# A change to a kernel

A Trainium2 kernel in raw Bass. Each change is traced through the code before it is run; then its result is given, and at the end why.

## The inputs

From the reference program:

~~~python
D_MODEL = 1024
BATCH = 1
SEQ = 1024
DEPTH = 1
N_HEADS = 8
N_KV_HEADS = 2
HEAD_DIM = 64
ATTN_WIDTH = N_HEADS * HEAD_DIM
CONV_CH = D_MODEL - ATTN_WIDTH
N_IDX_HEADS = 8
IDX_DIM = 64
TOPK_MAX = 256
CONV_K = 31
D_FF = 4 * D_MODEL
ROPE_THETA = 500000.0
Q_BLOCK = 128
EPS = 1e-6
SPLITS = (ATTN_WIDTH, N_KV_HEADS * HEAD_DIM, N_KV_HEADS * HEAD_DIM,
          N_IDX_HEADS * IDX_DIM, IDX_DIM, N_IDX_HEADS, 2 * CONV_CH)
D_IN = ATTN_WIDTH + 4 * N_KV_HEADS * HEAD_DIM // 2 + N_IDX_HEADS * IDX_DIM + IDX_DIM + N_IDX_HEADS + 2 * CONV_CH
CHUNK = 64
MIX_WIDTH = D_MODEL
POOL_WIDTH = D_MODEL // 2
POOL_GROUPS = 4
POOL_GROUP_DIM = POOL_WIDTH // POOL_GROUPS
POOL_WINDOWS = (2, 4, 8, 16)
GDN_WIDTH = MIX_WIDTH - POOL_WIDTH
GDN_HEADS = 4
GDN_HEAD_DIM = GDN_WIDTH // GDN_HEADS
CONV_WIDTH = 4
D_FF_2 = 4 * D_MODEL
IN_WIDTH = POOL_WIDTH + 4 * GDN_WIDTH + 2 * GDN_HEADS
_drawn_inputs = setup_inputs
def setup_inputs(seed=0):
    out = dict(first_inputs(seed))
    for name, value in second_inputs(seed + 1).items():
        if name != "x":
            out[name + "_2"] = value
    return out
def setup_inputs(seed=0):
    import zlib
    import numpy as np
    out = dict(_drawn_inputs(seed))
    spreads = {}
    factors = {'b_ada': 3.071,
     'g_mix': 8.0,
     'conv_b': 30.944,
     'conv_norm_g': 23.09,
     'conv_norm_b': 43.07,
     'g_mlp': 5.419,
     'norm_mix_2': 3.5,
     'gdn_norm_2': 22.654,
     'norm_mlp_2': 11.621,
     'norm_final_2': 7.854,
     'pool_scale_2': 3.428}
    for name, (base, spread) in spreads.items():
        noise = np.random.default_rng([zlib.crc32(name.encode()), seed]).standard_normal(out[name].shape)
        drawn = base * np.exp(spread * noise) if base else spread * noise
        out[name] = __import__('jax').numpy.asarray(drawn.astype(out[name].dtype))
    for name, factor in factors.items():
        out[name] = (out[name] * factor).astype(out[name].dtype)
    return out
~~~

## The kernel

This version passes the check below. Parts that the changes do not touch are left out, as marked.

~~~python
import math
from contextlib import ExitStack
import numpy as np
import concourse.bass as bass
from concourse import mybir
ACT = mybir.ActivationFunctionType
ALU = mybir.AluOpType
F32 = mybir.dt.float32
F32R = mybir.dt.float32r
BF16 = mybir.dt.bfloat16
I32 = mybir.dt.int32
I16 = mybir.dt.int16
U16 = mybir.dt.uint16
S = 1024
# ... lines 15 to 37 left out
FREQ = [1.0, 0.1939227432012558, 0.03760603070259094, 0.007292664609849453, 0.0014142135623842478,
        0.00027424818836152554, 5.3182957344688475e-05, 1.0313385246263351e-05]
N_O1 = 19
# ... lines 41 to 47 left out
class Queue:
    def __init__(self, sem):
        self.sem = sem
        self.ops = []
        self.at = 0.0
        self.ends = []
    def put(self, fn, after, us=0.1):
        self.at = max(self.at, ended(after, self)) + us
        self.ops.append((fn, after))
        self.ends.append(self.at)
        return (self, len(self.ops) - 1)
class Slot:
    def __init__(self, sem):
        self.sem = sem
        self.n = 0
        self.ends = {}
class Buffers:
    def __init__(self, n):
        self.idle = list(range(n))
        self.last = [[] for _ in range(n)]
    def take(self):
        while not self.idle:
            yield lambda: self.idle
        k = min(self.idle, key=lambda k: ended(self.last[k]))
        self.idle.remove(k)
        return k
    def give(self, k, *last):
        self.last[k] = flat(last)
        self.idle.append(k)
def ended(after, q=None):
    return max([who.ends[n] + (0.22 if who is q else 0.13) for who, n in flat(after)], default=0.0)
def together(threads, fresh):
    live = []
    def step(n):
        t = live[n]
        try:
            t[2] = next(t[0])
        except StopIteration:
            live.remove(t)
    def start(t):
        if callable(t[2]):
            return -1.0 if t[2]() else math.inf
        q, after = t[2][0:2]
        return max(q.at, ended(after, q))
    def rank(t):
        return t[1] if callable(t[2]) or len(t[2]) < 3 else t[2][2]
    threads = list(threads)
    while threads or live:
        for g, r in threads:
            live.append([g, r, None])
            step(len(live) - 1)
        threads = fresh[:]
        fresh.clear()
        if threads or not live:
            continue
        starts = [start(t) for t in live]
        first = min(starts)
        assert first < math.inf
        step(min((rank(t), s, n) for n, (t, s) in enumerate(zip(live, starts)) if s <= first + 0.2)[2])
        threads += fresh
        fresh.clear()
# ... lines 109 to 118 left out
def program(nc, A, out, dump=None):
    ctx = ExitStack()
    with ctx:
        sem = lambda name: ctx.enter_context(nc.semaphore(name))
        PE, AC, DV, PO, SP = (Queue(sem(n)) for n in ("s_pe", "s_act", "s_dve", "s_pool", "s_sp"))
        base = (nc.sbuf_base + 31) // 32 * 32
        KB = 1024
        def at(name, kb, shape, dt=F32):
            return nc.alloc_sbuf_tensor_at(name, shape, dt, offset=base + int(kb * KB))
        ps = ctx.enter_context(nc.psum_tensor("ps", [128, 4096], F32))
        def size(a):
            return math.prod(a.shape[1:])
        def small_type(a):
            return a.dtype in (BF16, I16, U16)
        def ts(q, o, i, s1, s2, op0, op1, *after, acc=None):
            n = size(o)
            us = 0.06 + n * (0.0011 if q is PO or i.name == "ps" else 0.00055)
            if acc is not None:
                return q.put(lambda e: e.tensor_scalar(o, i, s1, s2, op0, op1, accum_out=acc), flat(after), us + 0.13)
            if op1 is None:
                return q.put(lambda e: e.tensor_scalar(o, i, s1, None, op0), flat(after), us)
            return q.put(lambda e: e.tensor_scalar(o, i, s1, s2, op0, op1), flat(after), us)
        def tt(q, o, a, b, op, *after):
            us = 0.06 + size(o) * (0.165 if op == ALU.pow else 0.00225 if q is PO else 0.00105)
            return q.put(lambda e: e.tensor_tensor(o, a, b, op), flat(after), us)
        def stt(q, o, a, s, b, op0, op1, *after):
            return q.put(lambda e: e.scalar_tensor_tensor(out=o, in0=a, scalar=s, in1=b, op0=op0, op1=op1), flat(after),
                         0.06 + 0.00105 * size(o))
        def ttr(q, o, a, b, init, op0, op1, acc, *after):
            return q.put(lambda e: e.tensor_tensor_reduce(o, a, b, 1.0, init, op0, op1, acc), flat(after), 0.1 + 0.00105 * size(o))
        def cp(q, o, i, *after):
            return q.put(lambda e: e.tensor_copy(o, i), flat(after), 0.06 + 0.00105 * size(o))
        def act(o, i, f, *after, **kw):
            us = 0.2 + 0.00075 * size(o) + (0.2 if "accum_out" in kw else 0.0)
            return AC.put(lambda e: e.activation(o, i, f, **kw), flat(after), us)
        def mm(o, w, x, start, stop, *after):
            us = max(size(x), 64) * (0.00042 if x.dtype == F32R else 0.00168)
            return PE.put(lambda e: e.matmul(o, w, x, start=start, stop=stop), flat(after), us)
        def tr(o, i, idn, *after):
            return PE.put(lambda e: e.transpose(o, i, idn), flat(after), 0.11)
# ... lines 159 to 165 stand in the diff
        def memset(q, o, v, *after):
            return q.put(lambda e: e.memset(o, v), flat(after), 0.06 + 0.0003 * size(o))
        def bank(b, n=1):
            return ps[:, 512 * b:512 * (b + n)]
        vec = at("vec", 0, [128, NVEC])
# ... lines 171 to 173 left out
        WRAW, WHL, HH, Z = 5, 13, 45, 109
# ... lines 175 to 192 left out
        d_vec, d_cst, d_c, d_pos = (Slot(sem(n)) for n in ("d_vec", "d_cst", "d_c", "d_pos"))
        d_x = [Slot(sem(f"d_x{i}")) for i in range(8)]
        d_ada = [Slot(sem(f"d_ada{i}")) for i in range(4)]
        d_raw = [Slot(sem(f"d_raw{i}")) for i in range(2)]
        d_out = Slot(sem("d_out"))
        pairs = Buffers(4)
        class Weights:
            def __init__(self):
                self.n = len(STREAM)
                self.loaded = []
                self.split = []
                self.freed = {}
                self.held = [None] * 4
                self.user = [None] * 4
                self.limit = 4
            def slot(self, i):
                if i < N_O1:
                    return i if i < 4 else (i - 4) % 2
                if N_P2 <= i < N_O2:
                    return (i - N_P2) % 2
                return (i - N_O1) % 4 if i < N_P2 else (i - N_O2) % 4
            def load(self, n):
                for i in range(len(self.loaded), min(n, self.limit)):
                    self.loaded.append(dma(raw[i % 2][:, :, :], A["w"][STREAM[i]], d_raw[i % 2],
                                           self.split[i - 2] if i >= 2 else None))
            def upto(self, n):
                for i in range(len(self.split), min(n, self.n)):
                    self.load(i + 1)
                    k = self.slot(i)
                    s, r = whl[k], raw[i % 2]
                    before = [self.held[k], self.freed[self.user[k]] if self.user[k] is not None else None]
                    self.user[k] = i
                    hi = act(s[:, 0], r[:, :, :], ACT.Copy, self.loaded[i], before)
                    lo = tt(PO, s[:, 1], r[:, :, :], s[:, 0].bitcast(F32), ALU.subtract, hi)
                    self.split.append([hi, lo])
                    self.load(i + 2)
            def get(self, i):
                s = whl[self.slot(i)]
                return s[:, 0], s[:, 1], self.split[i]
            def free(self, i, tok):
                self.freed[i] = tok
        W = Weights()
        def gemm_steps(o, w, x, kts, first, last, *after):
            hi, lo, split = w
            tok = None
            todo = []
            for wk, xk in kts:
                for wp, xp in ((hi, x[0]), (hi, x[1]), (lo, x[0])):
                    for half in range(2):
                        todo.append((wp[:, wk], xp[:, xk, 512 * half:512 * (half + 1)], half))
            for n, (wp, xp, half) in enumerate(todo):
                tok = mm(o[:, 512 * half:512 * (half + 1)], wp, xp, first and n < 2, last and n >= len(todo) - 2,
                         *([split, *after] if n == 0 else []))
                yield 0.216
            return tok
        def finish(steps):
            while True:
# ... lines 250 to 345 left out
        for i in range(8):
# ... lines 347 to 360 left out
            if i < 2:
                lo = stt(DV, Hlo[:, i, :], s[:, :], mod[:, i:i + 1], Hhi[:, i, :].bitcast(F32), ALU.add, ALU.subtract, hi)
            else:
                a = ts(PO, s[:, :], s[:, :], 1.0, mod[:, i:i + 1], ALU.mult, ALU.add, hi)
                lo = tt(PO, Hlo[:, i, :], s[:, :], Hhi[:, i, :].bitcast(F32), ALU.subtract, a)
# ... lines 366 to 369 left out
        W.limit = W.n
# ... lines 371 to 375 left out
        a0 = act(ang[:, :], posi[:, :], ACT.Copy, t_pos, t_cst, scale=c("freq"))
        a1 = ts(DV, rt[0][:, :], ang[:, :], 1.0 / (2 * math.pi), MAGIC, ALU.mult, ALU.add, a0, t_dg)
        a1 = ts(DV, rt[0][:, :], rt[0][:, :], MAGIC, None, ALU.subtract, None, a1)
        for k in (C1, C2, C3):
            a1 = stt(DV, ang[:, :], rt[0][:, :], -k, ang[:, :], ALU.mult, ALU.add, a1)
        a1 = ts(DV, ang[:, :], ang[:, :], LIM, -LIM, ALU.min, ALU.max, a1)
        t_sin = act(sinT[:, :], ang[:, :], ACT.Sin, a1, scale=c("sgn"))
        a2 = act(rt[1][:, :], ang[:, :], ACT.Abs, a1)
        a2 = ts(DV, rt[1][:, :], rt[1][:, :], -1.0, math.pi / 2, ALU.mult, ALU.add, a2)
        t_cos = act(cosT[:, :], rt[1][:, :], ACT.Sin, a2)
        qi = at("qi", Z, [128, 4, 768])
        KHi, KLi = (at(n, Z + 16 + 4 * i, [128, 1024], F32R) for i, n in enumerate(("KHi", "KLi")))
        acc = [at(f"acc{i}", Z + 24 + 4 * i, [128, 1024]) for i in range(2)]
        q = at("q", Z, [128, 4, 1024])
        KH = [at(f"KH{g}", Z + 16 + 8 * g, [128, 1024], F32R) for g in range(2)]
        KL = [at(f"KL{g}", Z + 20 + 8 * g, [128, 1024], F32R) for g in range(2)]
        glu = [at(f"glu{j}", Z + 32 + j * 4.125, [128, 1056]) for j in range(4)]
        W2 = WHL + 16
        yv = [at("y0", Z + 48.5, [128, 1024])] + [at(f"y{j}", Z + 32 + (j - 1) * 4.125, [128, 1024]) for j in (1, 2)] + [at("y3", W2 + 8, [128, 1024])]
        NKEY = 128 * 33
        hik = at("hik", Z + 52.5, [128, NKEY], I16)
# ... lines 397 to 402 stand in the diff
        signs_out = [at(f"so{i}", W2 + 8 + 2 * i, [128, 1024], BF16) for i in range(2)]
        PT = [at(f"PT{i}", W2 + 2 + 2 * i, [128, 4, 128]) for i in range(3)]
        early_P = [at(f"eP{i}", HH + 48 + i, [128, 256]) for i in range(3)]
# ... lines 406 to 413 stand in the diff
        t_first = [None] * 4
        def first_product(n, kt, m):
            part, x = ((0, Hhi), (1, Hhi), (0, Hlo))[m]
            for half in range(2):
                t_first[n] = mm(bank(2 * n + half), w4[n][part][:, kt], x[:, kt, 512 * half:512 * half + 512], kt == 0 and m == 0,
# ... lines 419 to 427 left out
        for n in range(4):
            W.free(n, t_first[n])
        pairs.idle.clear()
        xfree = t_h
        hold = []
        hold.append(t_first)
        def rope(o, src, t0, src_tok, *after, rows=128):
            n = 1024 - t0
            k = yield from rots.take()
            yield DV, [src_tok, t_cos, *after]
            w = rot[k][0:rows, 0:n]
            src = src[0:rows]
            a = DV.put(lambda e: e.stream_shuffle(w, src, SWAP), flat([src_tok, rots.last[k], hold]), 0.06 + 0.00105 * n)
            b = tt(DV, o, src, cosT[0:rows, t0:1024], ALU.mult, src_tok, t_cos, *after)
            s = tt(PO, w, w, sinT[0:rows, t0:1024], ALU.mult, a, t_sin)
            yield DV, [s]
# ... lines 444 to 478 stand in the diff
            yield AC, [t]
            a_tok[j] = act(glu[j][:, 32:], bank(2 * p, 2), ACT.Copy, t, xfree)
            pairs.give(p, a_tok[j])
        def gate(j, p, t):
            k = yield from rots.take()
            yield AC, [t]
            b = act(rot[k][:, :], bank(2 * p, 2), ACT.Sigmoid, t, rots.last[k], hold)
            pairs.give(p, b)
            yield DV, [b]
            glu_tok[j] = tt(DV, glu[j][:, 32:], glu[j][:, 32:], rot[k][:, :], ALU.mult, a_tok[j], b)
            rots.give(k, glu_tok[j])
# ... lines 490 to 493 left out
        def conv_products():
            for j in range(3):
                yield lambda: j in glu_tok
                for k in range(1, 31):
                    yield lambda: len(prods) < 2
                    r = yield from rots.take()
# ... lines 500 to 507 left out
        def conv_pool():
            for j in range(3):
# ... lines 510 to 512 left out
                a = ts(PO, y[:, :], glu[j][:, 2:1026], v("conv_w", 31 * j), v("conv_b", j), ALU.mult, ALU.add, after)
                for k in range(1, 31):
# ... lines 515 to 517 left out
                    a = tt(PO, y[:, :], y[:, :], rot[r][:, :], ALU.add, a, m)
                    rots.give(r, a)
                y_tok[j] = a
        def conv_dve():
            yield lambda: 3 in glu_tok and len(signs_done) == 2
            a, y = None, yv[3]
            for k in range(31):
                yield DV, [glu_tok[3]]
                src, w = glu[3][:, 2 + k:1026 + k], v("conv_w", 93 + k)
                if k == 0:
                    a = ts(DV, y[:, :], src, w, v("conv_b", 3), ALU.mult, ALU.add, glu_tok[3], pads, hold, signs_done)
                else:
                    a = stt(DV, y[:, :], src, w, y[:, :], ALU.mult, ALU.add, a)
            y_tok[3] = a
        def key(p, t):
# ... lines 533 to 550 stand in the diff
            p = yield from pairs.take()
            yield PE, [a]
            o = bank(2 * p, 2)
# ... lines 554 to 566 stand in the diff
                n += 4
                if then is key:
                    yield lambda: "scores" in done
                p = yield from pairs.take()
                W.upto(min(n + 2, N_O1))
                t = yield from paced(gemm_steps(bank(2 * p, 2), W.get(n), (Hhi, Hlo), [(k, k) for k in range(8)], True, True, free[p]))
                W.free(n, t)
                fresh.append((then(*arg, p, t), 1))
            done["proj"] = t
# ... lines 576 to 579 left out
        t_key, t_qs = {}, {}
        def split_high(k, src, sl, *after):
            return [act(QS[k][0:64, 0:8:2, :], src[0:64, :, sl], ACT.Copy, *after, qs_free[k]),
                    act(QS[k][64:128, 1:8:2, :], src[64:128, :, sl], ACT.Copy, *after, qs_free[k])]
        def split_low(k, src, sl, hi):
            s = QS[k]
            return hi + [tt(DV, s[64:128, 0:8:2, :], src[0:64, :, sl], s[0:64, 0:8:2, :].bitcast(F32), ALU.subtract, hi[0]),
# ... lines 587 to 602 left out
        def scores():
            yield lambda: len(t_qr) == 4 and t_ws
            qr = [t_qr[n] for n in range(4)]
            yield AC, qr
            t_qs[7] = split_high(1, qi, slice(640, 768), qr, xfree, t_cos, t_sin)
            yield DV, t_qs[7]
            t_qs[7] = split_low(1, qi, slice(640, 768), t_qs[7])
            for i in (7, 6, 5, 4, 3, 2):
                n = 128 * (i + 1)
                k = i % 2
                s = yield from accs.take()
                x = acc[s]
                wait = []
                def add(h, a, p):
                    yield DV, [a]
                    if h == 0:
                        t = ts(DV, x[:, 0:n], bank(2 * p, 2)[:, 0:n], ws[:, i - 2, 0:1], 0.0, ALU.mult, ALU.add, a, t_ws, accs.last[s])
                    else:
                        t = stt(DV, x[:, 0:n], bank(2 * p, 2)[:, 0:n], ws[:, i - 2, h:h + 1], x[:, 0:n], ALU.mult, ALU.add, a, sums_of[0])
                    sums_of[0] = t
                    pairs.give(p, t)
                sums_of = [None]
                for h in range(8):
                    p = yield from pairs.take()
                    yield PE, [t_qs[i], t_ki, free[p]]
                    o = bank(2 * p, 2)
                    for c0 in range(0, n, 512):
                        c1 = min(n, c0 + 512)
                        mm(o[:, c0:c1], QS[k][:, h, :], KHi[:, c0:c1], True, False, t_qs[i], t_ki, free[p])
                        m = mm(o[:, c0:c1], QS[k][:, h, :], KLi[:, c0:c1], False, True)
                    wait.append((h, act(o[:, 0:n], o[:, 0:n], ACT.Relu, m, scale=0.125), p))
                    sl = slice(128 * (i - 3), 128 * (i - 2))
                    if h == 1 and i > 2:
                        t_qs[i - 1] = split_high((i - 1) % 2, qi, sl, qr, xfree, t_cos, t_sin)
                    if len(wait) > 1:
                        yield from add(*wait.pop(0))
                    if h == 3 and i > 2:
                        t_qs[i - 1] = split_low((i - 1) % 2, qi, sl, t_qs[i - 1])
                qs_free[k] = [m]
                yield from add(*wait.pop(0))
                fresh.append((sortable(i, s, sums_of[0]), 1))
            done["scores"] = [qs_free[0], qs_free[1]]
        SIGNS, COUNTS = ((7,), (6,)), ((2, 3), (4, 5))
# ... lines 646 to 655 left out
        def select(tiles, signs):
# ... lines 657 to 723 left out
            t_l = ts(DV, part(lack), part(need), -1.0, None, ALU.mult, None, t_need)
            for i in tiles:
                n = 128 * (i + 1)
                r = yield from rots.take()
                yield DV, rots.last[r]
                e, s = (rot[r][:, 512 * k:512 * (k + 1)].bitcast(U16)[:, 0:n] for k in range(2))
                g = rot[r][:, 512:1024].bitcast(BF16)[:, 0:n]
                a = ts(DV, e, span(hik, i), col(PA, i), None, ALU.is_equal, None, tA, keys[i], rots.last[r], hold)
# ... lines 732 to 735 left out
                a = ts(DV, g, span(hik, i), col(PA, i), NEG, ALU.is_le, ALU.mult, b)
                a = stt(DV, g, span(lok, i), col(PB, i), g, ALU.is_le, ALU.mult, a)
                t_mb[i] = stt(DV, span(mb, i), e, 0.0, g, ALU.is_equal, ALU.mult, a)
                rots.give(r, t_mb[i])
        mx, nb, sums, rec = sm(8), sm(8), sm(16), sm(8)
        units = [(i, h) for i in range(8) for h in range(8)]
        t_mix = []
# ... lines 743 to 748 stand in the diff
            pt_bank = [free[Tp], free[Tp]]
            st, sf = {}, {}
# ... lines 751 to 757 stand in the diff
                i, h = units[u]
                n = 128 * (i + 1)
                p = yield from pairs.take()
                yield PE, [t_qs[i], t_k[h // 4], free[p]]
                o = bank(2 * p, 2)
                for c0 in range(0, n, 512):
                    c1 = min(n, c0 + 512)
                    mm(o[:, c0:c1], QS[i % 2][:, h, :], KH[h // 4][:, c0:c1], True, False, t_qs[i], t_k[h // 4], free[p])
                    t = mm(o[:, c0:c1], QS[i % 2][:, h, :], KL[h // 4][:, c0:c1], False, True)
# ... lines 767 to 769 left out
            def peak(u):
                i, h = units[u]
                n = 128 * (i + 1)
                P, Sm = (early_P, early_S) if i < 2 else (late_P, late_S)
# ... lines 774 to 777 left out
                m = c("causal")[:, 256 - n:256] if i < 2 else mb[:, koff[i]:koff[i] + n]
                s, pb = Sm[u % 2][:, 0:n], P[u % len(P)][:, 0:n]
                a = ttr(DV, s, bank(2 * p, 2)[:, 0:n], m, NEG, ALU.add, ALU.max, mx[:, h:h + 1],
                        t, t_cst if i < 2 else t_mb[i], sf.get(("Sm", u % 2, i < 2)), t_h_read)
# ... lines 782 to 788 stand in the diff
                st[u, "exp"] = e
            def turn(u, j0):
                i, h = units[u]
                P = early_P if i < 2 else late_P
                pb = P[u % len(P)]
# ... lines 794 to 798 left out
                for j in range(j0, j1):
                    t = tr(o[:, 128 * (j - j0):128 * (j - j0 + 1)], pb[:, 128 * j:128 * (j + 1)], ident, st[u, "exp"], pt_bank[g % 2])
                a = act(PT[g % 3][:, 0:j1 - j0, :], o[:, 0:128 * (j1 - j0)].rearrange("p (j c) -> p j c", c=128),
                        ACT.Copy, t, pt_free[g % 3], hold)
                pt_bank[g % 2] = [a]
                st[u, "pt", j0] = g, a
                sf["P", u % len(P), i < 2] = t
            def pv(u, j0):
# ... lines 807 to 810 left out
                rows = slice(64 * (h % 2), 64 * (h % 2) + 64)
# ... lines 812 to 822 left out
            def outputs(i, t):
# ... lines 824 to 827 left out
                a = DV.put(lambda e: e.reciprocal(rec, sums[:, k:k + 8]), [st[8 * i + h, "exp"] for h in range(8)])
                sf["rec", i % 2] = a
                wide, bc = rot[r][:, 0:512], rot[r][:, 512:1024]
                a = cp(DV, wide.rearrange("p (h d) -> p h d", d=64), rec.unsqueeze(2).to_broadcast([128, 8, 64]), a, rots.last[r], hold)
                p = yield from pairs.take()
# ... lines 833 to 836 left out
                yield AC, [m]
                a = act(bc, b, ACT.Copy, m, rots.last[r])
                pairs.give(p, a)
                yield DV, [a, t]
                a = tt(DV, o, o, bc, ALU.mult, a, t)
                rots.give(r, a)
                sl = slice(128 * i, 128 * i + 128)
                ov = o.rearrange("p (j c) -> p j c", c=128)
                yield AC, [a]
                hi = act(Hhi[:, 0:4, sl], ov, ACT.Copy, a, t_h_read)
                yield DV, [hi]
# ... lines 848 to 854 stand in the diff
            yield from qk(0)
            yield from peak(0)
            yield from qk(1)
            for u in range(64):
                i, h = units[u]
                if u + 1 < 64:
                    yield from peak(u + 1)
# ... lines 862 to 868 stand in the diff
                    low(i + 1)
                for j0 in (0, 4):
                    if j0 <= i:
                        yield from turn(u, j0)
# ... lines 873 to 876 left out
            done["att"] = [st[63, "qk"][1], st[63, "exp"], t_mix[-1], t_qs[7], pt_free, pt_bank, o_free, sf["Sm", 0, False], sf["Sm", 1, False],
                           [t_mb[i] for i in t_mb]]
            pairs.give(Op, o_free)
            pairs.give(Tp, pt_bank)
# ... lines 881 to 884 left out
        def conv_norm():
            yield lambda: "proj" in done and len(y_tok) == 4
            t_h_read = done["proj"]
# ... lines 888 to 898 left out
            for j in range(4):
                yield DV, [b]
                t.append(stt(DV, yv[j][:, :], o, -1.0 / 512, yv[j][:, :], ALU.mult, ALU.add, b, y_tok[j]))
                s = act(lsq[(j + 1) % 2][:, :] if j else lsum[:, :], yv[j][:, :], ACT.Square, t[j], t_h_read, t_cv.get(j - 2), b)
                if j:
                    yield DV, [s]
                    s = tt(DV, lsum[:, :], lsum[:, :], lsq[(j + 1) % 2][:, :], ALU.add, s, t_cv.get(j - 1))
# ... lines 906 to 913 left out
                t[j] = tt(DV, yv[j][:, :], yv[j][:, :], o, ALU.mult, a)
            pairs.give(p, t)
            for j in range(4):
                yield AC, [t[j]]
                t[j] = act(yv[j][:, :], yv[j][:, :], ACT.Silu, t[j], scale=v("conv_norm_g", j), bias=v("conv_norm_b", j))
                hi = act(Hhi[:, 4 + j, :], yv[j][:, :], ACT.Copy, t[j], t_cv[3], a)
                t_cv["hi", j] = hi
        together([(index_keys(0, t_first[0]), 1)] + [(query_turn(n, n + 1, t_first[n + 1]), 1) for n in range(3)] + [(projections(), 2), (scores(), 0), *((select(tiles, True), 0) for tiles in SIGNS),
                 (select(COUNTS[0], False), 2), (select(COUNTS[1], False), 3), (attention(), 2), (conv_products(), 1), (conv_pool(), 4), (conv_dve(), 5), (conv_norm(), 2)], fresh)
        t_att = done["att"]
        t_proj = done["proj"]
        for j in range(4):
            lo = tt(PO if j % 2 else DV, Hlo[:, 4 + j, :], yv[j][:, :], Hhi[:, 4 + j, :].bitcast(F32), ALU.subtract, t_cv["hi", j], t_att)
            t_mix.append([t_cv["hi", j], lo])
        conv_all = [y_tok[j] for j in range(4)]
        W.held[2] = [pt for pt in (t_att, jnk_free)]
        W.held[3] = [conv_all, t_mix, t_att]
        W.upto(N_O1 + 2)
        XT = at("XT", Z, [128, 8, 1024])
        t_xt = [dma(XT[:, i, :], A["x"][i], d_x[i], t_att if i >= 4 else t_qs[7]) for i in range(8)]
        ada = [at(f"adb{i}", Z + kb, [128, 1024]) for i, kb in enumerate((60.75, 64.75, 81, 85))]
        cs2 = at("cs2", Z + 93, [128, 1024])
        a = dma(cs2[:, :], A["c"].to_broadcast([128, 1024]), d_c, t_att, conv_all)
# ... lines 937 to 940 left out
        def modulations():
            loaded = 0
            for n, j in enumerate(mods):
                while loaded < min(32, n + (3 if n < 21 else 2)):
# ... lines 945 to 951 left out
        def square_sums(acc_, sq, *after):
            last = {0: [], 1: []}
# ... lines 954 to 971 left out
        def output(n0, t_in, ready, drain, halves):
            for hf in range(2):
                sl = slice(512 * hf, 512 * hf + 512)
                for i in range(8):
# ... lines 976 to 978 left out
                    hi, lo, split = W.get(n)
# ... lines 980 to 998 left out
        def norm1(hf):
# ... lines 1000 to 1003 left out
            for i in range(8):
# ... lines 1005 to 1012 left out
                if PO.at < DV.at:
                    a = ts(PO, s[:, :], s[:, :], 1.0, mod[:, 24 + i:25 + i], ALU.mult, ALU.add, hi)
                    lo = tt(PO, Hlo[:, i, sl], s[:, :], Hhi[:, i, sl].bitcast(F32), ALU.subtract, a)
                else:
                    yield DV, [hi]
                    lo = stt(DV, Hlo[:, i, sl], s[:, :], mod[:, 24 + i:25 + i], Hhi[:, i, sl].bitcast(F32), ALU.add, ALU.subtract, hi, t_half[hf])
# ... lines 1019 to 1025 left out
        def mlp(n0, t_in, start, t_res, scale, drain, cap, by_half):
# ... lines 1027 to 1036 left out
            def up(f, p, hf):
                n = chunk["up", f // 2] + f % 2
                hi, lo, split = W.get(n)
# ... lines 1040 to 1049 left out
            def hidden(f, p, t):
# ... lines 1051 to 1065 left out
                if DV.at < PO.at - 1.0:
                    yield DV, [hi]
                    lo = tt(DV, Ulo[u][:, :], r[:, :], Uhi[u][:, :].bitcast(F32), ALU.subtract, hi)
                else:
                    lo = tt(PO, Ulo[u][:, :], r[:, :], Uhi[u][:, :].bitcast(F32), ALU.subtract, hi)
                r_free[f] = lo
                u_tok[f] = [hi, lo]
            def down(g):
# ... lines 1074 to 1077 left out
                for sl in HALVES if g == 15 and by_half else (slice(0, 1024),):
                    for d in range(8):
# ... lines 1080 to 1083 left out
                        for j in range(2):
                            hi, lo, split = ws_[j]
# ... lines 1086 to 1121 left out
        def main1():
            yield from output(N_O1, t_in1, lambda i: 16 + i in t_mod, drain1, t_half)
# ... lines 1124 to 1138 left out
        d_sp = [Slot(sem(f"d_sp{i}")) for i in range(8)]
        t_in2, t_spill, sq_tok, t_gg = [], [], [], []
        def next_rows(d, a):
            if not t_gg:
                old = [t_x1[0, 1], t_h2[1][7], t_mod[47]]
# ... lines 1144 to 1146 left out
            lo = stt(DV, Hlo[:, d, :], XT[:, d, :], gg[:, d:d + 1], Hhi[:, d, :].bitcast(F32), ALU.mult, ALU.subtract, hi)
# ... lines 1148 to 1161 left out
        (_, KN), (_, KTp), (_, QT), (_, VN), (QD2, QD) = (
            heads4(n, 8 * i) for i, n in enumerate(("KN", "KTp", "QT", "VN", "QD")))
# ... lines 1164 to 1179 left out
        d_cst2, d_wpool = Slot(sem("d_cst2")), Slot(sem("d_wpool"))
# ... lines 1181 to 1204 left out
        def inv_norm(h, src, sq, scale, bias, *after):
            r = rn[rn_n[0] % 4]
            old = rn_free[rn_n[0] % 4]
# ... lines 1208 to 1218 left out
        def prep_natural(kind, h):
            def go():
                src, dst = (KTp[h], KN[h]) if kind == "k" else (QT[h], QD[h])
                o, old, s = job_banks()
# ... lines 1223 to 1231 left out
        def prep_turn(kind, h):
            def go():
                src, dst = (KN[h], KTp[h]) if kind == "k" else (QD[h], QT[h])
                o, old, s = job_banks()
# ... lines 1236 to 1242 left out
        def prep_decayed(h):
            def go():
                o, old, s = job_banks()
# ... lines 1246 to 1250 left out
        def prep_value(h):
            def go():
                o, old, s = job_banks()
# ... lines 1254 to 1259 left out
        def gates():
            o, old, s = job_banks()
# ... lines 1262 to 1285 left out
        def cumulate():
            o, old, s = job_banks()
# ... lines 1288 to 1301 left out
        SILUZ = [at(f"siluz{j}", Z + 4 * j, [128, 1024]) for j in range(4)]
# ... lines 1303 to 1305 left out
        def pool(g):
# ... lines 1307 to 1311 left out
            for s in range(g + 1):
                dst = padd[s % 2]
# ... lines 1314 to 1323 left out
            def product():
                o, old, s = job_banks()
# ... lines 1326 to 1334 left out
        def norms2():
            o, old, s = job_banks()
# ... lines 1337 to 1398 left out
        def delta(p):
            heads = (2 * p, 2 * p + 1)
            pend = []
            def rest_of(it, h, g, gc, t_d, t_qk):
                DT = scr[0] if it % 2 == 0 else scr[2]
# ... lines 1404 to 1416 left out
            for h in heads:
                for g in range(2):
                    DT = scr[0] if it % 2 == 0 else scr[2]
# ... lines 1420 to 1463 left out
            for g in range(2):
                sl = slice(4 * g, 4 * g + 4)
                S_ = []
                for i, h in enumerate(heads):
                    La, Lb, Qf = sets[i]
                    N = KTp[h][:, sl, :]
                    old = [lt[i], tok["DT", 0], tok["DT", 1], tok["gmt"]] if i == 0 else [lt[i], r, q]
# ... lines 1471 to 1518 left out
            t_v, t_S, t_o, t_read = [bf[4]], [bf[5]], [bf[6]], {}
# ... lines 1520 to 1583 left out
        def gate_out(h):
            o, old, s = job_banks()
# ... lines 1586 to 1589 left out
            lo = tt(PO, Hlo[:, 4 + h, :], SILUZ[h][:, :], Hhi[:, 4 + h, :].bitcast(F32), ALU.subtract, hi)
# ... lines 1591 to 1609 left out
        for g in range(4):
            hi = act(Hhi[:, g, :], pout[g][:, :], ACT.Copy, tok["pout", g], tok["gemm"])
            lo = tt(PO, Hlo[:, g, :], pout[g][:, :], Hhi[:, g, :].bitcast(F32), ALU.subtract, hi)
# ... lines 1613 to 1615 left out
        d_xt = [Slot(sem(f"d_xt{i}")) for i in range(8)]
        rbc = at("rbc", Z + 84, [128, 1024])
        o, old, s = job_banks()
# ... lines 1619 to 1627 left out
        W.held[2] = W.held[3] = [pair_end[1], tok["scr"], tok["gemm"], [tok["pout", g] for g in range(4)], tok["xread"]]
# ... lines 1629 to 1641 left out
        def split4(hf):
            sl = HALVES[hf]
            for i in range(8):
# ... lines 1645 to 1648 left out
                lo = stt(DV, Hlo[:, i, sl], XT[:, i, sl], v("norm_mlp_2", i), Hhi[:, i, sl].bitcast(F32), ALU.mult, ALU.subtract, hi)
# ... lines 1650 to 1692 left out
        for dst, ap in tail:
            last = [(q, len(q.ops) - 1) for q in (PE, AC, DV, PO) if q.ops]
            dma(dst, ap, d_out, last)
        needed = {}
        for q in queues:
            for _, after in q.ops:
                for who, n in after:
                    if isinstance(who, Queue):
                        needed.setdefault(who.sem.name, set()).add(n)
        rank = {k: {n: r + 1 for r, n in enumerate(sorted(s))} for k, s in needed.items()}
        def emit(q, e):
            seen = {}
            mine = rank.get(q.sem.name, {})
            for n, (fn, after) in enumerate(q.ops):
                for who, m in after:
                    val = rank[who.sem.name][m] if isinstance(who, Queue) else m
                    if seen.get(who.sem.name, 0) < val:
                        e.wait_ge(who.sem, val)
                        seen[who.sem.name] = val
                ins = fn(e)
                if n in mine:
                    ins.then_inc(q.sem, 1)
        with nc.Block() as block:
            @block.sync
            def _(e):
                emit(SP, e)
                e.wait_ge(d_out.sem, d_out.n)
            @block.tensor
            def _(e):
                emit(PE, e)
            @block.scalar
            def _(e):
                emit(AC, e)
            @block.vector
            def _(e):
                emit(DV, e)
            @block.gpsimd
            def _(e):
                emit(PO, e)
def constants():
    k = np.zeros((128, NCST), np.float32)
    def put(name, a):
        at, n = CST[name]
        k[:, at:at + n] = a
# ... lines 1737 to 1745 stand in the diff
    put("after", i > j)
    put("future", np.where(j < i, NEG, 0.0))
    put("m64", (i // 64 == j // 64) & (i % 64 < 32) & (j % 64 >= 32))
    put("m128", (i < 64) & (j >= 64))
    put("block", i // 32 == j // 32)
    put("strict", j[:, 0:32] > i % 32)
    put("eye", j[:, 0:32] == i % 32)
    put("count", 1.0 / (1.0 + j[:, 0:16]) + 0.0 * i)
    return k
def layout(inp):
    g = {n: np.asarray(a) for n, a in inp.items()}
    f = np.float32
    def cols(a):
        return np.ascontiguousarray(a.reshape(-1, 128).T)
    parts = []
    for name in VEC:
        a = g[name]
        a = a[0] if a.ndim > 1 else a
        if name in ("conv_w", "conv_w_2"):
            taps, ch = a.shape
            parts.append(a.T.reshape(ch // 128, 128, taps).transpose(1, 0, 2).reshape(128, -1))
        elif name in ("a_log_2", "dt_bias_2"):
            parts.append(np.broadcast_to(a[None, :], (128, 4)))
        else:
            parts.append(cols(a))
    vec = np.ascontiguousarray(np.concatenate(parts, 1))
    def up(w):
        k, n = w.shape
# ... lines 1774 to 1780 stand in the diff
    def mlp(wu, wd):
        u, d = up(wu), wd.reshape(32, 128, 8, 128)
        out = []
        for k in range(17):
            if k < 16:
# ... lines 1786 to 1788 left out
        return np.concatenate(out, 0)
    w2 = g["w_in_2"][0]
    cols2 = {"p": 0, "q": 512, "k": 1024, "v": 1536, "z": 2048}
    w2 = [np.concatenate([w2[:, 2560:2568], np.zeros((1024, 120), f)], 1) if n == "ab" else
          w2[:, cols2[n[0]] + 128 * int(n[1]):cols2[n[0]] + 128 * int(n[1]) + 128] for n in ORDER2]
    chunks = [up(w1), up(g["w_out"][0]), mlp(g["w_up"][0], g["w_down"][0]), up(np.concatenate(w2, 1)),
              up(g["w_out_2"][0]), mlp(g["w_up_2"][0], g["w_down_2"][0])]
    w = np.ascontiguousarray(np.concatenate(chunks, 0))
    return {
        "x": np.ascontiguousarray(g["x"][0].T).reshape(8, 128, 1024),
        "c": np.ascontiguousarray(g["c"]).reshape(1, 1024),
        "pos": np.ascontiguousarray(g["positions"]).reshape(1, 1024),
# ... lines 1801 to 1818 left out
~~~

## The check

Each version is built for the chip and then run in the instruction-level simulator with its race detector on. The run must end, and the outputs must be finite and agree with the reference within bounds. A version can fail by a data race, a semaphore race, a deadlock, NaN or inf, wrong values, a read of memory that it has not written, or a refusal by the build. The simulator fills memory that was never written with NaN and refuses most reads of bytes that still belong to an earlier tile. The race detector takes semaphore waits and drains, with what follows from them, as order. Queue order serves between TensorE's matmuls and transposes, except in the row-tile case below; on another engine it does not order a compute instruction's write after an earlier compute instruction's read, whatever the distance. It also counts as data races, when nothing orders them, two engines on one PSUM bank and 32-partition quadrant, reads included; two matmuls from different row tiles of one tiling mode into one bank and quadrant; and two Pool instructions in which different Q7 cores both read or both write the same 16 partitions, the cores being counted from each operand's start partition. A wait on an engine's compute instruction covers its earlier compute instructions. Most reads of SBUF or PSUM bytes last written under another tensor's name are refused, padding included.

## Change 1, to the kernel above

~~~diff
--- before.py
+++ after.py
@@ -159,7 +159,7 @@
         def dma(o, i, slot, *after):
             slot.n += 16
             t = SP.put(lambda e: e.dma_start(o, i).then_inc(slot.sem, 16), flat(after), 0.45)
-            bus[0] = max(bus[0], SP.ends[t[1]]) + 128 * size(o) * 4 / 3.5e5
+            bus[0] = max(bus[0], SP.ends[t[1]]) + math.prod(o.shape) * 4 / 3.5e5
             slot.ends[slot.n] = bus[0] + 2.0
             return (slot, slot.n)
         bus = [0.0]
@@ -397,6 +397,7 @@
         mb = at("mb", Z + 52.5, [128, NKEY], BF16)
         lok = at("lok", Z + 60.75, [128, NKEY], U16)
         V = at("V", Z + 69, [128, 8, 128])
+        park = at("park", Z + 69, [128, 1024])
         QS = [at(f"QS{i}", Z + 73 + 4 * i, [128, 8, 128], F32R) for i in range(2)]
         rot = [at("rot0", Z + 89, [128, 1024]), at("rot1", Z + 93, [128, 1024]), at("rot2", W2 + 12, [128, 1024])]
         jnk = [at("jnk0", Z + 97, [128, 896], U16), at("jnk1", W2, [128, 1024], U16)]
@@ -406,8 +407,10 @@
         early_S = [at(f"eS{i}", HH + 52 + i, [128, 256]) for i in range(2)]
         late_P = [at(f"P{i}", Z + 81 + 4 * i, [128, 1024]) for i in range(2)]
         late_S = [at(f"Sm{i}", HH + 54 + 4 * i, [128, 1024]) for i in range(2)]
-        SWAP = [(p + 8) % 16 if p < 16 else p for p in range(32)]
+        SWAP = [(p + 8) % 16 + p // 16 * 16 for p in range(32)]
         rots, accs = Buffers(3), Buffers(2)
+        d_rot = [Slot(sem(f"d_rot{i}")) for i in range(3)]
+        d_ki, d_park, d_k = Slot(sem("d_ki")), Slot(sem("d_park")), Slot(sem("d_k"))
         rots.last[0] = rots.last[1] = [t_cos, t_sin]
         fresh = []
         w4 = [W.get(n) for n in range(4)]
@@ -444,35 +447,57 @@
             r = tt(DV, o, o, w, ALU.add, s, b)
             rots.give(k, r)
             return r, b
-        t_qr, t_ki, t_ws, glu_tok, t_k, t_v, t_q, done = {}, [], [], {}, [], [], [], {}
+        t_qr, t_ki, t_ws, t_park, glu_tok, t_k, t_v, t_q, done = {}, [], [], [], {}, [], [], {}, {}
+        def queries(n, dst, tokens, p, t, *after):
+            w = dst.shape[2]
+            k = yield from rots.take()
+            src, o = bank(2 * p, 2)[:, 1024 - w:1024], rot[k][:, 0:w]
+            if n == 0:
+                a, rd = yield from rope(o, src, 1024 - w, t, rots.last[k], hold)
+            else:
+                yield AC, [t, rots.last[k]]
+                a = rd = act(o, src, ACT.Copy, t, rots.last[k], hold)
+            pairs.give(p, rd)
+            yield SP, [a]
+            for h in range(8):
+                r = 64 * (h % 2) + 16 * n
+                a = dma(dst[r:r + 16, h // 2, :], o[16 * h:16 * h + 16, :], d_rot[k], a, after)
+            rots.give(k, a)
+            tokens[n] = a
         def query_turn(n, p, t):
-            t_qr[n], rd = yield from rope(qi[:, n, :], bank(2 * p, 2)[:, 256:1024], 256, t, xfree)
-            pairs.give(p, rd)
+            yield from queries(n, qi, t_qr, p, t, xfree)
         wif, kr = acc
         small_1 = small_at[0]
         ws = sm(48).rearrange("p (i h) -> p i h", h=8)
         def index_keys(p, t):
+            k = yield from rots.take()
             yield AC, [t]
             t_wif = act(wif[:, :], bank(2 * p, 2), ACT.Copy, t, xfree)
-            pairs.give(p, t_wif)
-            r, rd = yield from rope(kr[0:64, :], wif[:, :], 0, t_wif, xfree, rows=64)
-            hi0 = act(KHi[0:64, :], kr[0:64, :], ACT.Copy, r, xfree)
-            hi1 = act(KHi[64:128, :], kr[0:64, :], ACT.Copy, r, xfree)
-            yield DV, [hi0]
-            lo0 = tt(DV, KLi[0:64, :], kr[0:64, :], KHi[0:64, :].bitcast(F32), ALU.subtract, hi0, xfree)
-            lo1 = tt(DV, KLi[64:128, :], kr[0:64, :], KHi[0:64, :].bitcast(F32), ALU.subtract, hi0, xfree)
-            t_ki.extend([hi0, hi1, lo0, lo1])
+            r, rd = yield from rope(kr[0:64, :], bank(2 * p, 2), 0, t, xfree, rows=64)
+            pairs.give(p, t_wif, rd)
+            kf = rot[k]
+            yield SP, [r]
+            for b in (0, 64):
+                dma(kf[b:b + 16, :], kr[0:16, :], d_ki, r, rots.last[k], hold)
+                a = dma(kf[b + 16:b + 64, :], wif[64:112, :], d_ki, t_wif)
+            t_park.append(dma(park[0:32, :], kr[16:48, :], d_park, r, xfree))
+            yield AC, [a]
+            hi = act(KHi[:, :], kf[:, :], ACT.Copy, a, xfree)
+            yield DV, [hi]
+            lo = tt(DV, KLi[:, :], kf[:, :], KHi[:, :].bitcast(F32), ALU.subtract, hi)
+            rots.give(k, lo)
+            t_ki.extend([hi, lo])
             p = yield from pairs.take()
             yield PE, [t_wif]
             for i in range(2, 8):
                 a = tr(bank(2 * p, 2)[:, 128 * (i - 2):128 * (i - 1)], wif[:, 128 * i:128 * (i + 1)], ident, t_wif, free[p])
             yield DV, [a]
-            t_ws.append(ts(DV, ws, bank(2 * p, 2)[:, 0:768].rearrange("p (i c) -> p i c", c=128)[:, :, 64:72],
+            t_ws.append(ts(DV, ws, bank(2 * p, 2)[:, 0:768].rearrange("p (i c) -> p i c", c=128)[:, :, 48:56],
                            8 ** -0.5, None, ALU.mult, None, a))
             pairs.give(p, t_ws[0])
             accs.idle.clear()
             for k in range(2):
-                accs.give(k, t_ws, t_ki)
+                accs.give(k, t_ws, t_ki, t_park)
         pads = [memset(PO, glu[j][:, 0:32], 0.0, xfree) for j in range(4)]
         a_tok = {}
         def gate_input(j, p, t):
@@ -533,18 +558,22 @@
             yield lambda: "scores" in done and len(t_key) == 6
             kf = q[:, 3, :]
             old = [done["scores"], [t_key[i] for i in t_key]]
-            r, rd = yield from rope(kf, bank(2 * p, 2), 0, t, old)
-            pairs.give(p, rd)
+            yield AC, [t]
+            a = act(kf, bank(2 * p, 2), ACT.Copy, t, old)
+            pairs.give(p, a)
+            yield SP, [a]
             for g in range(2):
-                mine, other = slice(64 * g, 64 * g + 64), slice(64 - 64 * g, 128 - 64 * g)
-                a = act(KH[g][mine, :], kf[mine, :], ACT.Copy, r, old)
-                b = act(KH[g][other, :], kf[mine, :], ACT.Copy, r, old)
+                for b in (0, 64):
+                    dma(q[b:b + 16, g, :], park[16 * g:16 * g + 16, :], d_k, t_park, old)
+                    d = dma(q[b + 16:b + 64, g, :], kf[64 * g:64 * g + 48, :], d_k, a)
+            t_park.append(d)
+            for g in range(2):
+                yield AC, [d]
+                a = act(KH[g][:, :], q[:, g, :], ACT.Copy, d, old)
                 yield DV, [a]
-                d = tt(DV, KL[g][mine, :], kf[mine, :], KH[g][mine, :].bitcast(F32), ALU.subtract, a, old)
-                e = tt(DV, KL[g][other, :], kf[mine, :], KH[g][mine, :].bitcast(F32), ALU.subtract, a, old)
-                t_k.append([a, b, d, e])
+                t_k.append([a, tt(DV, KL[g][:, :], q[:, g, :], KH[g][:, :].bitcast(F32), ALU.subtract, a, old)])
         def value(p, t):
-            yield lambda: "scores" in done and len(t_key) == 6
+            yield lambda: "scores" in done and len(t_key) == 6 and len(t_park) == 2
             yield AC, [t]
             a = act(q[:, 2, :], bank(2 * p, 2), ACT.Copy, t, done["scores"], [t_key[i] for i in t_key])
             pairs.give(p, a)
@@ -554,13 +583,11 @@
             for b in range(8):
                 t = tr(o[:, 128 * b:128 * (b + 1)], q[:, 2, 128 * b:128 * (b + 1)], ident, a, free[p])
             yield AC, [t]
-            t_v.append(act(V[:, :, :], o.rearrange("p (b c) -> p b c", c=128), ACT.Copy, t, xfree))
+            t_v.append(act(V[:, :, :], o.rearrange("p (b c) -> p b c", c=128), ACT.Copy, t, t_park))
             pairs.give(p, t_v[0])
         def query(n, p, t):
             yield lambda: len(t_k) == 2 and t_v
-            r, rd = yield from rope(q[:, n, :], bank(2 * p, 2), 0, t, t_k, t_v)
-            pairs.give(p, rd)
-            t_q.append(r)
+            yield from queries(n, q, t_q, p, t, t_k, t_v)
         def projections():
             todo = ([query_turn, 3], *([f, j] for j in range(4) for f in (gate_input, gate)), [key], [value], *([query, n] for n in range(4)))
             for n, (then, *arg) in enumerate(todo):
@@ -743,6 +770,7 @@
         def attention():
             yield lambda: "proj" in done and len(t_q) == 4
             t_h_read = done["proj"]
+            all_q = [t_q[n] for n in range(4)]
             Op = yield from pairs.take()
             Tp = yield from pairs.take()
             o_free = [free[Op], free[Op]]
@@ -751,7 +779,7 @@
             pt_n = [0]
             pt_free = [None] * 3
             def high(i):
-                t_qs[i] = split_high(i % 2, q, slice(128 * i, 128 * i + 128), t_q)
+                t_qs[i] = split_high(i % 2, q, slice(128 * i, 128 * i + 128), all_q)
             def low(i):
                 t_qs[i] = split_low(i % 2, q, slice(128 * i, 128 * i + 128), t_qs[i])
             def qk(u):
@@ -782,7 +810,7 @@
                 pairs.give(p, a)
                 b = ts(DV, nb[:, h:h + 1], mx[:, h:h + 1], -0.125, None, ALU.mult, None, a, sf.get(("nb", h)))
                 k = 8 * (i % 2) + h
-                e = act(pb, s, ACT.Exp, b, sf.get(("P", u % len(P), i < 2)), t_h_read, t_q, t_cos, t_sin, sf.get(("rec", i % 2)),
+                e = act(pb, s, ACT.Exp, b, sf.get(("P", u % len(P), i < 2)), t_h_read, all_q, t_cos, t_sin, sf.get(("rec", i % 2)),
                         scale=0.125, bias=nb[:, h:h + 1], accum_out=sums[:, k:k + 1])
                 sf["Sm", u % 2, i < 2] = e
                 sf["nb", h] = e
@@ -848,7 +876,7 @@
                 lo = tt(DV, Hlo[:, 0:4, sl], ov, Hhi[:, 0:4, sl].bitcast(F32), ALU.subtract, hi, t_h_read)
                 o_free[i % 2] = [lo]
                 t_mix.append([hi, lo])
-            yield AC, [t_q]
+            yield AC, all_q
             high(0)
             yield DV, [t_qs[0]]
             low(0)
@@ -862,7 +890,7 @@
                 if u + 2 < 64:
                     yield from qk(u + 2)
                 if h == 1 and i < 7:
-                    yield AC, [t_q]
+                    yield AC, all_q
                     high(i + 1)
                 if h == 3 and i < 7:
                     yield DV, [t_qs[i + 1]]
@@ -1737,9 +1765,8 @@
     p = np.arange(128)
     put("ident", np.eye(128))
     put("causal", np.concatenate([np.zeros((128, 128)), np.where(p[None, :] <= p[:, None], 0.0, NEG)], 1))
-    r = p % 64
-    put("freq", np.where(r < 16, np.array(FREQ, np.float32)[r % 8], 0.0)[:, None])
-    put("sgn", np.where(r < 8, -1.0, 1.0)[:, None])
+    put("freq", np.array(FREQ, np.float32)[p % 8][:, None])
+    put("sgn", np.where(p % 16 < 8, -1.0, 1.0)[:, None])
     i, j = p[:, None], p[None, :]
     put("upto", i <= j)
     put("mid", (i <= j) * 1.0 - (i <= 63))
@@ -1774,7 +1801,12 @@
         return w.reshape(8, 128, n // 128, 128).transpose(2, 1, 0, 3)
     w1 = g["w_in"][0]
     qc, kc, vc, qic = w1[:, 0:512], w1[:, 512:640], w1[:, 640:768], w1[:, 768:1280]
-    kiw = np.concatenate([w1[:, 1280:1352], np.zeros((1024, 56), f)], 1)
+    z = lambda n: np.zeros((1024, n), f)
+    kic = w1[:, 1280:1344]
+    kiw = np.concatenate([kic[:, 0:16], kc[:, 0:16], kc[:, 64:80], w1[:, 1344:1352], z(8), kic[:, 16:64], z(16)], 1)
+    kc = np.concatenate([kc[:, 16:64], z(16), kc[:, 80:128], z(16)], 1)
+    by_features = lambda w: w.reshape(1024, 8, 4, 16).transpose(0, 2, 1, 3).reshape(1024, 512)
+    qc, qic = by_features(qc), by_features(qic)
     cu = w1[:, 1352:2376]
     cu = np.concatenate([cu[:, 128 * j + o:128 * j + o + 128] for j in range(4) for o in (0, 512)], 1)
     w1 = np.concatenate([kiw, qic, cu, kc, vc, qc], 1)
~~~

### Trace

1. The diff, hunk by hunk.
   - `dma`: the cost model counts `math.prod(o.shape)`; planning only.
   - `park` at Z+69, 4 KiB, over the bytes of `V`.
   - `SWAP` now rotates both halves of 32 partitions; new slots `d_rot[0..2]`, `d_ki`, `d_park`, `d_k`.
   - `queries` is new: rot buffer, then eight DMAs into `qi` or `q`; `query_turn` uses it.
   - `index_keys`: takes a rot, ropes from PSUM rather than `wif`, fills `kf` and `park` by DMA; weight columns move from 64:72 to 48:56.
   - `key`: ACT copy to `q[:,3]`, eight DMAs into `q[:,0:2]`, then `KH`/`KL`.
   - `value`: waits for `t_park`; `query` uses `queries`.
   - `attention`: `t_q` becomes a dict, read through `all_q`.
   - `constants`: `freq` and `sgn` of period 8 and 16; `layout`: columns of `w1` reordered.

2. Layout values. `by_features` turns columns into (group, head, 16), so tile n holds features 16n..16n+15 of head h at rows 16h. `queries` sends rows 16h:16h+16 to row 64*(h%2)+16n of tile h//2. Head 0, n=0 goes to row 0 of tile 0; head 5, n=2 to row 96 of tile 2; head 7, n=3 to rows 112:128 of tile 3. `split_high` reads rows 0:64 as even heads and 64:128 as odd ones: agreement. Only n=0 is rotated, and its 128 rows have period 16, which fits `SWAP`, `freq` and `sgn`.

3. `kiw`: 16+16+16+8+8 = 64 columns, then 48, then 16, in all 128. Weights sit at 48:56, matching the new slice. `kf` rows 0:16 and 64:80 come from `kr[0:16]`, rows 16:64 and 80:128 from `wif[64:112]`; every row is written. `park[0:32]` takes `kr[16:48]`, both key heads. In `key`, `park[16g:16g+16]` plus `kf[64g:64g+48]` fill both halves of `q[:,g]`; the zero columns of `kc` are skipped. Values close.

4. Could a DMA semaphore be met by the wrong increments? The Trainium skill's DMA page says two DMAs in flight on one semaphore make an intermediate count unreliable. `d_ki` has four DMAs and is awaited only at 64; `d_k` has eight, awaited only at 128, the last `d`. `d_park` has one. In `queries` each DMA carries the previous `a`, so `d_rot[k]` climbs 16, 32, ... 128 with one in flight; the next user of that rot waits on `rots.last[k]`. Closed.

5. Aliases. `accs.give(k, t_ws, t_ki, t_park)` keeps `acc` from overwriting `wif` and `kr` before the park and key DMAs end. `V` is written after `t_park`, and `value` waits for `len(t_park) == 2`, so the `park` reads in `d_k` are complete. `query` waits on `t_k` and `t_v`, covering readers of `q[:,0:2]`, `q[:,3]` and `q[:,2]`. `park` is written and read under its own name, after `r`, which follows `t_cos`, `t_sin` and `xfree`.

6. Can rots run out? Start order: `index_keys` takes rot2 (its `last` is empty, so it ends at 0.0). `query_turn(0)` takes another and its `rope` takes the third in the same step. `query_turn(1)` and `(2)` wait. `index_keys` then needs a second rot inside `rope`, which `query_turn(0)` gives back at `rots.give(k, r)`. No cycle in the start. Some lines of the convolution threads are left out, so their holds are not judged.

7. PSUM in `index_keys`. The lines are `t_wif = act(wif[:, :], bank(2 * p, 2), ACT.Copy, t, xfree)` and the new `r, rd = yield from rope(kr[0:64, :], bank(2 * p, 2), 0, t, xfree, rows=64)`. With p=0 these are banks 0 and 1. ACT reads all 128 partitions. In `rope`, DVE's `stream_shuffle` reads rows 0:64 of the same banks, as does `tt(DV, o, src, cosT...)`. Is DVE held behind the ACT copy? The removed call passed `wif` and `t_wif` as `src_tok`; the new one passes `t`, the TensorE token.

8. The shuffle's waits are `[src_tok, rots.last[k], hold]`. `src_tok` is `t_first[0]` and `hold` is `t_first`: TensorE tokens that do not depend on `t_wif`. The multiply adds `t_cos` (an ACT instruction earlier than `t_wif`; a wait covers earlier ones, not later) and `xfree`.

9. Could `rots.last[k]` order it by chance? A rot given by `query_turn(1)` would carry a chain from an ACT copy possibly queued after `t_wif`. But the first rot to come free is the inner one of `query_turn(0)`, with `last = r`: a DVE add behind a Pool multiply and DVE reads, with no ACT copy on the path. When it is given, the waiting threads `index_keys`, `query_turn(1)` and `query_turn(2)` share start -1 and rank 1, and `step(min(...))` picks the lowest place, `index_keys`, provided its ACT step has been made; that needs only `t_first[0]`, the earliest product. `projections` has rank 2 and could not enter `W.upto` before, since `pairs.idle` was cleared and the first pair is given only after that rope. So no later ACT split stands behind `r`.

10. Thus ACT's read and DVE's shuffle of banks 0 and 1, quadrants 0 and 1, have no semaphore path either way. The Trainium skill's PSUM page counts a ScalarE read with a VectorE read on one bank and quadrant as a collision, and the check does too. `pairs.give(p, t_wif, rd)` protects only the next writer.

11. The other new PSUM reads have one reader each: `key` copies by ACT alone, and `queries` either ropes on DVE or copies on ACT. The fault in step 7 is on the printed lines and comes first, near the start of the concurrent part. The forecast is a PSUM bank conflict between ACT and DVE, reported as a data race, while values would otherwise agree.

Verdict before the run: it fails with a data race (chance of passing: 5 in 100).

### Result

The version failed with a data race.

~~~text
PsumBankConflict: PSUM bank conflict (core 0): DVE READ(ps) and the earlier Activation READ(ps) both use PSUM bank 0, partitions 0-31, and nothing orders them: the earlier instruction is Activation instruction #27 and engine DVE is only synchronized with Activation instructions through #26.
Prior Instruction I-13122 : ACT Activation wait:S[s_pool]>=18 out=[dt.float32@acc0_82_set:[[1024, 128], [1, 1024]]] in=[dt.float32@ps_set:[[4096, 128], [1, 1024]], 0, 1, 0] func=ActivationFunctionType.Copy  update:S[s_act]++1
Current Instruction I-15466 : DVE StreamShuffle wait:S[s_dve]>=53 out=[dt.float32@rot1_105_set:[[1024, 64], [1, 1024]]] in=[dt.float32@ps_set:[[4096, 64], [1, 1024]]] mask=(8, 9, 10, 11, 12, 13, 14, 15, 0, 1, 2, 3, 4, 5, 6, 7, 24, 25, 26, 27, 28, 29, 30, 31, 16, 17, 18, 19, 20, 21, 22, 23)  update:S[s_dve]++1
~~~

## Trying a fix

Steps 7 and 8 found it. Activation #27, I-13122, is `t_wif`, writing `acc0` from `ps`; I-15466 is the `SWAP` shuffle of `rope`, writing `rot1`. DVE is synchronized only through #26. The repair must order `rope` after `t_wif`, as its `src_tok`.

~~~diff
--- before.py
+++ after.py
@@ -474,5 +474,5 @@
             yield AC, [t]
             t_wif = act(wif[:, :], bank(2 * p, 2), ACT.Copy, t, xfree)
-            r, rd = yield from rope(kr[0:64, :], bank(2 * p, 2), 0, t, xfree, rows=64)
+            r, rd = yield from rope(kr[0:64, :], bank(2 * p, 2), 0, t_wif, xfree, rows=64)
             pairs.give(p, t_wif, rd)
             kf = rot[k]
~~~

Both PSUM readers in `rope`, the shuffle and the cosine multiply, then wait for `t_wif`, which itself waits for the TensorE token, so the banks have one reader at a time. No buffer or semaphore is added. The changed start shifts the plan, and `index_keys` still holds one rot while it takes another; a later fault in the DMA moves could have been hidden. Their waits and values recount as sound, so a pass is likely. Chance of passing: 87 in 100.

The patched version passed the check.

The run confirms that ordering `rope` behind `t_wif` removes the conflict and that no later fault shows in the simulator; the patched version was not run on a chip. The patch cures the fault and keeps the direct PSUM read. As in the failing version, the pair stays taken until the DVE reads end. Reading `wif` in `rope`, as before the change, was another place to mend.

## Why change 1 failed

The rule stands in the stated check and on the Trainium skill's PSUM page: two engines on one bank and quadrant collide, reads included. Before change 1, `rope` read `wif` in SBUF after `t_wif`, so ScalarE was the pair's one reader. On a chip, overlapping ScalarE and VectorE reads raise `PSUM_COLLISION` and mostly return wrong data. Nothing in the failing version forbids the overlap; whether it would happen was not run.

The trace in hindsight. The forecast was right, and steps 7 and 8 decided it. Step 9 is borne out: the message shows the shuffle writing `rot1`, the buffer that `query_turn(0)`'s inner `rope` takes after `rot2` and `rot0`. The counts in step 4 stand on recount: 64 on `d_ki`, 128 on `d_k`. The patched version keeps the new layout, `park` and the DMA slots, and its pass bears out steps 2 to 5 for the simulator. Step 6 left the convolution threads unjudged because lines are missing; the patched version ends without a deadlock under the same rot takes. No second fault was named.

To carry over. When a change makes a second engine read a PSUM pair directly instead of the SBUF copy, check that one of the two engines' reads of that bank and quadrant waits, directly or through other waits, for the other; the producer's token, or a release that lists both readers, does not order the two reads.
